# A change to a kernel

A Trainium2 kernel in Tile. Each change is traced through the code before it is run; then its result is given, and at the end why.

## The inputs

From the reference program:

~~~python
D_MODEL = 1024
BATCH = 1
SEQ = 1024
DEPTH = 1
DEC_BATCH = 8
DEC_SEQ = 1
PAST_LEN = 8192
PAGE_SIZE = 128
D_CONV = D_MODEL
CONV_A_W = 3
N_HEADS = 8
HEAD_K = 128
HEAD_V = 128
D_K = N_HEADS * HEAD_K
D_V = N_HEADS * HEAD_V
D_QKV = 2 * D_K + D_V
CONV_B_W = 4
CHUNK = 64
EPS = 1e-6
IN_SIZES = (D_CONV, D_CONV, D_CONV, D_CONV, D_QKV, D_V, N_HEADS, N_HEADS, D_MODEL, D_MODEL)
IN_COLS = sum(IN_SIZES)
kernel_name = "hybrid_shortconv_gdn_decode_step"
_drawn_inputs = setup_inputs
def setup_inputs(seed: int = 0) -> dict:
    key = jax.random.key(seed)
    ks = jax.random.split(key, 24)
    f32 = jnp.float32
    def nrm(k, shape, s):
        return jax.random.normal(k, shape, f32) * s
    dt = jnp.exp(jax.random.uniform(ks[14], (DEPTH, N_HEADS), f32, np.log(1e-3), np.log(1e-1)))
    dt_bias = dt + jnp.log(-jnp.expm1(-dt))
    return {
        "x_prompt": nrm(ks[0], (BATCH, SEQ, D_MODEL), 1.0),
        "x_sample": nrm(ks[1], (DEC_BATCH, DEC_SEQ, D_MODEL), 1.0),
        "c_prompt": nrm(ks[2], (BATCH, D_MODEL), 1.0),
        "c_sample": nrm(ks[3], (DEC_BATCH, D_MODEL), 1.0),
        "state_conv_a": nrm(ks[4], (DEPTH, DEC_BATCH, CONV_A_W - 1, D_CONV), 1.0),
        "state_conv_qkv": nrm(ks[5], (DEPTH, DEC_BATCH, CONV_B_W - 1, D_QKV), 1.0),
        "state_delta": nrm(ks[6], (DEPTH, DEC_BATCH, N_HEADS, HEAD_K, HEAD_V), 0.1),
        "ada_w": nrm(ks[7], (DEPTH, D_MODEL, 3 * D_MODEL), 0.5 * D_MODEL ** -0.5),
        "ada_b": nrm(ks[8], (DEPTH, 3 * D_MODEL), 0.01),
        "norm_pre": 1.0 + nrm(ks[9], (DEPTH, D_MODEL), 0.05),
        "w_in": nrm(ks[10], (DEPTH, D_MODEL, IN_COLS), D_MODEL ** -0.5),
        "conv_a_w": nrm(ks[11], (DEPTH, CONV_A_W, D_CONV), CONV_A_W ** -0.5),
        "conv_b_w": nrm(ks[12], (DEPTH, CONV_B_W, D_QKV), CONV_B_W ** -0.5),
        "a_log": jnp.log(jax.random.uniform(ks[13], (DEPTH, N_HEADS), f32, 1.0, 16.0)),
        "dt_bias": dt_bias,
        "onorm_w": 1.0 + nrm(ks[15], (DEPTH, HEAD_V), 0.05),
        "w_out_a": nrm(ks[16], (DEPTH, D_CONV, D_MODEL), D_CONV ** -0.5),
        "w_out_b": nrm(ks[17], (DEPTH, D_V, D_MODEL), D_V ** -0.5),
        "w_o": nrm(ks[18], (DEPTH, D_MODEL, D_MODEL), D_MODEL ** -0.5),
        "norm_post": 1.0 + nrm(ks[19], (DEPTH, D_MODEL), 0.05),
    }
def setup_inputs(seed=0):
    import zlib
    import numpy as np
    out = dict(_drawn_inputs(seed))
    spreads = {}
    factors = {'ada_b': 2.714, 'onorm_w': 6.181, 'norm_post': 3.626}
    for name, (base, spread) in spreads.items():
        noise = np.random.default_rng([zlib.crc32(name.encode()), seed]).standard_normal(out[name].shape)
        drawn = base * np.exp(spread * noise) if base else spread * noise
        out[name] = __import__('jax').numpy.asarray(drawn.astype(out[name].dtype))
    for name, factor in factors.items():
        out[name] = (out[name] * factor).astype(out[name].dtype)
    return out
~~~

## The kernel

This version passes the check below. Parts that the changes do not touch are left out, as marked.

~~~python
from contextlib import ExitStack
import concourse.bass as bass
import concourse.tile as tile
from concourse import mybir
from concourse.masks import make_identity
from concourse._compat import with_exitstack
F32 = mybir.dt.float32
F32R = mybir.dt.float32r
I32 = mybir.dt.int32
AF = mybir.ActivationFunctionType
ALU = mybir.AluOpType
PSUM = bass.MemoryType.PSUM
DRAM = bass.MemoryType.DRAM
P = 128
D = 1024
NK = 8
S = 1024
NB = 8
NT = S + NB
NH = 8
C = 128
NC = S // C
GW = 344
GROUPS = [(0, GW), (GW, GW), (2 * GW, GW)]
# ... lines 25 to 29 left out
COL_H, COL_C, COL_B, COL_Z, COL_Q, COL_K, COL_V = 0, 1024, 2048, 3072, 4096, 5120, 6144
COL_ZB, COL_BA, COL_GA, COL_GB = 7168, 8192, 8208, 9232
BIG = 1.0e30
NT4 = 6
DYN = 2048
HT = NT // 2
PW = HT // 2
NSL, NSR = 22, 7
SAME = 130.0
CROSS = 60.0
SLK = 450.0
SG = 3
RG = ((0, 344), (344, 344), (688, 336))
NAW = 8
NAH = 3
FG = (4, 1, 1, 1)
X_LEAD = 4
X_NEXT = 8
NGR = ((0, 5), (5, 9))
A_LEAD = 2
A_NEXT = 4
NDV = (0, 1, 2, 3, 4, 5, 6, 7)
HDV = ()
XDV = (0, 2, 4, 6)
WKS = (slice(0, 4), slice(4, 8))
CHV = ((0, 528), (528, 1056))
class Sched:
    def __init__(self):
        self.clk = dict.fromkeys(("V", "A", "PE", "GP", "SY", "DMA"), 0.0)
        self.cur = None
        self.chain = True
        self.table = None
        self.cold, self.run = True, 0.0
    def note(self, eng, cost, lat=0.0):
        if self.cur:
            ready = self.cur.t + (CROSS if self.cur.eng != eng else 0.0 if eng == "PE" else SAME)
        else:
            ready = self.clk["PE"] + CROSS if eng in "VA" else 0.0
        t = max(self.clk[eng], ready)
        if eng == "PE" and self.cold:
            if t > self.clk[eng] + 300.0:
                self.run = t
# ... lines 72 to 85 left out
        self.cur.t, self.cur.eng = max(self.cur.t, t), None
# ... lines 87 to 89 left out
        self.cur.t = max([self.cur.t] + [self.clk[e] for e in engs])
        self.cur.eng = None
# ... lines 92 to 138 left out
):
    nc = tc.nc
    sched = Sched()
    V, A, PE, GP, SY = (Paced(e, n, sched) for e, n in (
        (nc.vector, "V"), (nc.scalar, "A"), (nc.tensor, "PE"), (nc.gpsimd, "GP"), (nc.sync, "SY")))
    cpool = ctx.enter_context(tc.tile_pool(name="const", bufs=1, side="left"))
    wpool = ctx.enter_context(tc.tile_pool(name="weights", bufs=2, side="left"))
    dram = ctx.enter_context(tc.tile_pool(name="scratch", bufs=1, space=DRAM))
    psum = {}
    def ps_main():
        return psum["pm"].tile([P, 512], F32, tag="pm", name="pm_t")
    def ps_aux():
        return psum["pa"].tile([P, 512], F32, tag="pa", name="pa_t")
    def tt(out, a, b, op):
        V.tensor_tensor(out=out, in0=a, in1=b, op=op)
# ... lines 154 to 160 left out
    def store(out, in_):
        sched.loose()
        SY.dma_start(out=out, in_=in_)
        sched.loose(False)
    def act(out, in_, func, **kw):
        A.activation(out=out, in_=in_, func=func, **kw)
    def split(hi, lo, src):
        A.copy(out=hi, in_=src)
# ... lines 169 to 173 left out
        for _ in range(3):
# ... lines 175 to 193 left out
    GP.affine_select(out=triu, in_=ones, pattern=[[1, P]], compare_op=ALU.is_ge, fill=0.0, base=0,
                     channel_multiplier=-1)
    m_strict = cpool.tile([P, P], F32, name="m_strict")
    GP.memset(m_strict, 0.0)
    GP.affine_select(out=m_strict, in_=m_strict, pattern=[[-1, P]], compare_op=ALU.is_gt, fill=BIG, base=0,
                     channel_multiplier=1)
    m_causal = cpool.tile([P, P], F32, name="m_causal")
    GP.memset(m_causal, 0.0)
    GP.affine_select(out=m_causal, in_=m_causal, pattern=[[1, P]], compare_op=ALU.is_ge, fill=-BIG, base=0,
                     channel_multiplier=-1)
# ... lines 204 to 212 left out
    cP = cpool.tile([P, NK, 64], F32R, name="cP")
# ... lines 214 to 224 left out
    yB_s = cpool.tile([P, NH, NB], F32, name="yB_s")
    gsc = dram.tile([NC * NH, C], F32, name="gsc")
    smp = dram.tile([2, NB, NH], F32, name="smp")
    gatesc = dram.tile([9, D], F32, name="gatesc")
    sA = dram.tile([NH, NC, 4, 32, 32], F32, name="sA")
    sT = dram.tile([NH, NC, 4, 32, 32], F32, name="sT")
    gBsc = dram.tile([NK, P, NT], F32, name="gBsc")
# ... lines 232 to 237 stand in the diff
        PE.transpose(out, in_, ident[:n, :n])
    xpool = tc.alloc_tile_pool(name="xpool", bufs=1, side="right")
    xh = xpool.tile([P, NK, NT], F32R, name="xh")
    xl = xpool.tile([P, NK, NT], F32R, name="xl")
    tap_b = lambda t, w: vecs[:, 32 + w * 24 + t:33 + w * 24 + t]
    tap_a = lambda t, w: vecs2[:, w * 8 + t:w * 8 + t + 1]
    onorm = vecs2[:, 24:25]
    bg = []
    def startup(jobs):
        sp = tc.alloc_tile_pool(name="start", bufs=1, side="left")
        pb = tc.alloc_tile_pool(name="startp", bufs=1, space=PSUM)
# ... lines 249 to 251 left out
        cx = sp.tile([64, D], F32, name="cx")
        rows = sp.tile([P, P], F32, name="rows")
        rows2 = sp.tile([25, P], F32, name="rows2")
        hrow = sp.tile([P, D], F32, name="hrow")
        xs = [sp.tile([P, D], F32, name=f"xs{i}") for i in range(8)] + [cx[32:32 + NB]]
        xsT = sp.tile([P, NK, NB], F32, name="xsT")
        GP.memset(hrow, 0.0)
        V.memset(cP.bitcast(F32), 0.0)
        cT = sp.tile([P, NK, 64], F32, name="cT")
        GP.memset(cT, 0.0)
        SY.dma_start(out=cx[0:NB, :], in_=c_sample)
        SY.dma_start(out=cx[NB:9, :], in_=c_prompt)
        SY.dma_start(out=xs[8], in_=x_sample[:, 0, :])
        A.dma_start(out=rows[0:24, :], in_=ada_b[0].rearrange("(t p) -> t p", p=P))
        A.dma_start(out=rows[24:32, :], in_=norm_pre[0].rearrange("(t p) -> t p", p=P))
        A.dma_start(out=rows[32:128, :], in_=conv_b_w[0].rearrange("w (t p) -> (w t) p", p=P))
        A.dma_start(out=rows2[0:24, :], in_=conv_a_w[0].rearrange("w (t p) -> (w t) p", p=P))
        A.dma_start(out=rows2[24:25, :], in_=onorm_w)
# ... lines 270 to 276 left out
        def load_ada(i0, i1):
            for g, w, hf in units[i0:i1]:
                c0 = (D if w == 0 else 0) + 2 * g * P
                r_ = aw[g, w, hf] = sp.tile([P, 4, 256], F32, tag="aw", name="aw", bufs=NAW)
# ... lines 281 to 307 left out
        pt = bank(7)
# ... lines 309 to 311 left out
        A.copy(out=cP[:, :, 0:9], in_=cT[:, :, 0:9])
        tt(cP[:, :, 32:41], cT[:, :, 0:9], cP[:, :, 0:9].bitcast(F32), ALU.subtract)
        pt = bank(6)
# ... lines 315 to 326 left out
        def norm_gen():
# ... lines 328 to 331 left out
            for r0, r1 in NGR:
# ... lines 333 to 339 left out
                sr = ss[:, r0:r1]
# ... lines 341 to 363 left out
        parts = {}
        def split_gen():
            for g in range(4):
                for w, hf in ((0, 0), (0, 1), (1, 0), (1, 1)):
                    raw = aw[g, w, hf]
                    yield from until(("a", g, w, hf))
                    if 2 * w + hf < 4 - FG[g]:
                        yield
                        hi = sp.tile([P, 4, 256], F32R, tag="ahi", name="ahi", bufs=NAH)
                        lo = sp.tile([P, 4, 256], F32R, tag="alo", name="alo", bufs=NAH)
# ... lines 374 to 441 left out
        def mdl_gen():
            hx = {}
            for k in range(NK):
# ... lines 445 to 454 left out
                for half in range(2):
# ... lines 456 to 458 left out
                    src, a_, b_ = xb.pop((k, half)), s1[:, k, 8:9], sh[:, k, 8:9]
# ... lines 460 to 474 left out
        def main_gen():
            for k in range(NK):
# ... lines 477 to 480 left out
                _, hi, lo = wq[0]
                for ps, (g0, gn) in zip(acc, GROUPS):
                    gs = slice(g0, g0 + gn)
# ... lines 484 to 513 left out
        sched.cold = False
        return pb, acc
    def step(e):
        sched.cur = e
        sched.chain = True
# ... lines 519 to 523 left out
        sched.cur = None
        sched.chain = True
    def slot():
        for e in list(bg):
            if e.t + e.slk <= sched.clk["PE"]:
                step(e)
    def start(gen):
        bg.append(Strand(gen, sched.cur.t if sched.cur else sched.clk["PE"]))
    def finish(gen):
        for e in list(bg):
            while e in bg and e.gen is gen:
                step(e)
    def force(cond):
        n = 0
        while not cond():
            e = min(bg, key=lambda e: e.t)
            sched.clk["PE"] = max(sched.clk["PE"], e.t)
            for e in list(bg):
                if e.t <= sched.clk["PE"]:
                    t0 = e.t
                    step(e)
                    if e.t == t0:
                        e.t += 100.0
            n += 1
            assert n < 100000, "a strand never ends"
    def flag(*key):
        return lambda: flags.get(key)
    class Slots:
# ... lines 552 to 554 left out
        def extend(self, pool, tag, n, width):
            self.free += [(pool, f"{tag}{i}", width) for i in range(n)]
        def ready(self, n=1):
            return len(self.free) >= n
# ... lines 559 to 561 left out
        def get(self, name, w):
            i = min((i for i in self.free if i[2] >= w), key=lambda i: i[2])
            self.free.remove(i)
            t = i[0].tile([P, i[2]], F32, tag=i[1], name=name)
            v = t[:, :w]
            self.held[id(v)] = (i, v)
            return v
        def give(self, v):
            self.free.append(self.held.pop(id(v))[0])
    class Rows:
        def __init__(self, rows, part):
            self.rows, self.part = rows, part
        def __getitem__(self, i):
            return self.rows[i[1]][self.part][i[0], i[2]]
    def when(*conds):
        while not all(c() for c in conds):
            yield
    wq = {}
    def w_load(jobs, i):
        if i >= len(jobs):
            return
        w_ap, c0, n = jobs[i][0:3]
        raw = wpool.tile([P, NK, P], F32, tag="wraw", name="wraw", bufs=3)
        SY.dma_start(out=raw[:, :, :n], in_=w_ap[0, :, c0:c0 + n].rearrange("(k p) c -> p k c", p=P))
        wq[i] = [raw, None, None]
    def w_split(jobs, i, lo):
        if i >= len(jobs):
            return
        e, n = wq[i], jobs[i][2]
        if not lo:
            e[1] = wpool.tile([P, NK, P], F32R, tag="whi", name="whi", bufs=2)
            for ks in WKS:
                A.copy(out=e[1][:, ks, :n], in_=e[0][:, ks, :n])
        else:
            e[2] = wpool.tile([P, NK, P], F32R, tag="wlo", name="wlo", bufs=2)
            for ks in WKS:
                tt(e[2][:, ks, :n], e[0][:, ks, :n], e[1][:, ks, :n].bitcast(F32), ALU.subtract)
    def run(jobs, first, stop):
        for i in range(first, stop):
            w_ap, c0, n, src, before, evac, after = jobs[i]
            if before:
                before()
            if i + 2 < stop:
                w_load(jobs, i + 2)
            _, hi, lo = wq.pop(i)
            rh, rl = src()
            for gi, (g0, gn) in enumerate(GROUPS):
                ps = ps_main()
                for k in range(NK):
                    if isinstance(rh, Rows):
                        force(lambda: k in rh.rows)
                    PE.matmul(ps[:n, :gn], lhsT=hi[:, k, :n], rhs=rh[:, k, g0:g0 + gn], start=k == 0, stop=False)
                    PE.matmul(ps[:n, :gn], lhsT=hi[:, k, :n], rhs=rl[:, k, g0:g0 + gn], start=False, stop=False)
                    PE.matmul(ps[:n, :gn], lhsT=lo[:, k, :n], rhs=rh[:, k, g0:g0 + gn], start=False,
                              stop=k == NK - 1)
                    if k < NK - 1:
                        slot()
                    if gi == 1 and k in (1, 4) and i + 1 < stop:
                        w_split(jobs, i + 1, k == 4)
                evac(gi, g0, gn, ps)
                if gi == 2 and after:
                    after()
                slot()
# ... lines 625 to 627 left out
    jobs = []
# ... lines 629 to 632 left out
        pt = ps_aux()
# ... lines 634 to 643 left out
        SY.dma_start(out=al, in_=a_log.to_broadcast([P, NH]))
        SY.dma_start(out=db, in_=dt_bias.to_broadcast([P, NH]))
# ... lines 646 to 667 left out
        pt = ps_aux()
# ... lines 669 to 680 left out
        pt = ps_aux()
# ... lines 682 to 684 left out
        SY.dma_start(out=gsc, in_=gcr)
        act(u[:NB, 0, :], xg[:NB, 8, :], AF.Exp)
        SY.dma_start(out=smp[0], in_=u[:NB, 0, :])
        SY.dma_start(out=smp[1], in_=beta[:NB, 8, :])
        SY.dma_start(out=gbs.rearrange("p a b h -> p (a b h)"),
                     in_=smp.rearrange("a b h -> (a b h)").unsqueeze(0).to_broadcast([P, 2 * NB * NH]))
        flags["ba"] = True
    flags = {}
# ... lines 693 to 732 left out
        SY.dma_start(out=gcB, in_=gsc.rearrange("(c h) i -> h c i", h=NH)[h].unsqueeze(0).to_broadcast([P, NC, C]))
# ... lines 734 to 750 left out
        st.update(gcB=gcB, DB=DB, DA=DA)
    junk = lambda: bp.tile([P, C], F32, tag="junk", name="junk", bufs=1)
    def delta_gen(h, st):
# ... lines 754 to 764 left out
        for src, sq in ((0, ssk), (1, ssq)):
# ... lines 766 to 791 left out
        for half in range(2):
# ... lines 793 to 799 left out
            for c2 in (2 * half, 2 * half + 1):
                pt = ps_aux().rearrange("p (c n) -> p c n", c=2)
                for i in range(2):
                    cs = slice((2 * c2 + i) * C - half * 512, (2 * c2 + i + 1) * C - half * 512)
# ... lines 804 to 826 left out
        SY.dma_start(out=Tt, in_=sA[h].rearrange("c b r j -> (c b) r j"))
        t_at, sched.cur.t = sched.cur.t, t_kk
        vp = bp.tile([P, NC, C], F32, tag="vp", name="vp", bufs=2)
        for half in range(2):
# ... lines 831 to 845 left out
        sched.cur.t = max(sched.cur.t, t_at)
# ... lines 847 to 858 left out
        SY.dma_start(out=sT[h].rearrange("c b r j -> (c b) r j"), in_=Tt)
# ... lines 860 to 862 left out
        SY.dma_start(out=Tn, in_=sT[h].rearrange("c b r j -> (b r) c j"))
# ... lines 864 to 876 left out
        for p in range(2):
            b1 = slice(64 * p, 64 * p + 32)
            b2 = slice(64 * p + 32, 64 * p + 64)
# ... lines 880 to 884 left out
        for p in (0, 1):
            b1 = slice(64 * p, 64 * p + 32)
            b2 = slice(64 * p + 32, 64 * p + 64)
# ... lines 888 to 901 left out
        pt = ps_aux().rearrange("p (c j) -> p c j", j=64)
        for c in range(NC):
            PE.matmul(pt[0:64, c, :], lhsT=DB[64:128, c, 0:64], rhs=U[64:128, c, 64:128], start=True, stop=True)
        A.copy(out=Qs[0:64], in_=pt[0:64])
        flags[("inv", h)] = True
        yield
        pt = ps_aux().rearrange("p (c j) -> p c j", j=64)
        for c in range(NC):
            PE.matmul(pt[0:64, c, :], lhsT=T11[:, c, :], rhs=Qs[0:64, c, :], start=True, stop=True)
        A.copy(out=U[0:64, :, 64:128], in_=pt[0:64])
# ... lines 912 to 918 left out
        for c in range(NC):
            cs = slice(c * C, (c + 1) * C)
# ... lines 921 to 962 left out
        yb = on_
        for half in range(2):
# ... lines 965 to 976 left out
        st = {}
# ... lines 978 to 999 left out
        st = {}
# ... lines 1001 to 1009 left out
        st = {}
# ... lines 1011 to 1060 left out
    def sample_gen(h):
# ... lines 1062 to 1066 left out
        SY.dma_start(out=s0, in_=state_delta[0, :, h].rearrange("b d e -> d b e"))
        kk, qq = qs_s[:, h, :, 0], qs_s[:, h, :, 1]
# ... lines 1069 to 1073 left out
        pt = ps_aux()
# ... lines 1075 to 1084 left out
        tt(ks, kk, rk_, ALU.mult)
# ... lines 1086 to 1091 left out
        pq = ps_aux()
# ... lines 1093 to 1096 left out
        pqv = pq[:, 0:2 * NB].rearrange("p (n t) -> p n t", t=2)
        r, t_ = sm("r"), sm("t")
        o_ = os_all[:, h, :]
        tt(r, pqv[:, :, 0], fk, ALU.mult)
        tt(r, v_s[:, h, :], r, ALU.subtract)
        tt(r, r, be_, ALU.mult)
        tt(o_, pqv[:, :, 1], fq, ALU.mult)
# ... lines 1104 to 1110 stand in the diff
        rT = bp.tile([NB, P], F32, tag="sm_rT", name="sm_rT")
        V.tensor_copy(out=rT, in_=pt[:NB, 0:P])
        SY.dma_start(out=rsc[h], in_=rT)
        rB = rB_.rearrange("p (b e) -> p b e", e=C)
        SY.dma_start(out=rB, in_=rsc[h].unsqueeze(0).to_broadcast([P, NB, C]))
        yield
        for b in range(NB):
# ... lines 1118 to 1121 left out
        store(n_delta_s[0, :, h].rearrange("b d e -> d b e"), s0)
        T4.give(s0_)
        T4.give(rB_)
        flags["smp", h] = True
    def sample_norm_gen():
        while not flags.get(("smp", NH - 1)):
# ... lines 1128 to 1133 left out
        pt = ps_aux()
# ... lines 1135 to 1139 left out
        store(yBsc[:, :, S:NT].rearrange("h p n -> p h n"), yB_s)
    def conv_state_gen(branch):
        if branch == "b":
            SY.dma_start(out=n_conv_qkv_s[0, :, 0:2, :], in_=state_conv_qkv[0, :, 1:3, :])
            which = (last_q, 11, 24, n_conv_qkv_p, n_conv_qkv_s, 2)
        else:
            SY.dma_start(out=n_conv_a_s[0, :, 0, :], in_=state_conv_a[0, :, 1, :])
            which = (last_a, 10, NK, n_conv_a_p, n_conv_a_s, 1)
        for src, n, nt, o_p, o_s, row in (which,):
            for t0 in range(0, nt, 4):
                pt = ps_aux()
                for t in range(4):
                    transpose(pt[:n, t * P:(t + 1) * P], src[:, t0 + t, :])
                while not T4.ready():
                    yield
                lq = T4.get("lq", 512)
                A.copy(out=lq[:n], in_=pt[:n, :])
                cs = slice(t0 * P, (t0 + 4) * P)
                store(o_p[0, 0, :, cs], lq[0:n - NB, :])
                store(o_s[0, :, row, cs], lq[n - NB:n, :])
                T4.give(lq)
                yield
    def rowgate_gen():
        for c0, n in RG:
            pt = ps_aux()
            for k in range(NK):
                yield from when(lambda: T4.ready(2))
                r_, v_ = T4.get("rg_r", NT), T4.get("rg", NT)
                raw, hi, lo = r_[:, 0:n], v_[:, 0:n].bitcast(F32R), v_[:, GW:GW + n].bitcast(F32R)
                SY.dma_start(out=raw, in_=ada_w[0, k * P:(k + 1) * P, 2 * D + c0:2 * D + c0 + n])
                yield
                A.copy(out=hi, in_=raw)
                yield
                tt(lo, raw, hi.bitcast(F32), ALU.subtract)
                yield
                PE.matmul(pt[:64, 0:n], lhsT=cP[:, k, :], rhs=hi, start=k == 0, stop=False)
                PE.matmul(pt[:64, 0:n], lhsT=cP[:, k, :], rhs=lo, start=False, stop=k == NK - 1)
                T4.give(v_)
                T4.give(r_)
            yield from when(lambda: T4.ready())
            v_ = T4.get("rg_g", NT)
            g, ab, npw = (v_[:9, i * GW:i * GW + n] for i in range(3))
            SY.dma_start(out=ab, in_=ada_b[:, 2 * D + c0:2 * D + c0 + n].to_broadcast([9, n]))
            SY.dma_start(out=npw, in_=norm_post[:, c0:c0 + n].to_broadcast([9, n]))
            yield
            A.copy(out=g, in_=pt[32:41, 0:n])
            tt(g, g, pt[0:9, 0:n], ALU.add)
            tt(g, g, ab, ALU.add)
            tt(g, g, npw, ALU.mult)
            store(gatesc[:, c0:c0 + n], g)
            T4.give(v_)
            yield
    def hook(i, f):
        w_ap, c0, n, src, before, evac, after = jobs[i]
        jobs[i] = (w_ap, c0, n, src, (lambda: (before() if before else None, f())), evac, after)
    gates = [(COL_GB, t, gBsc) for t in range(NK)] + [(COL_GA, t, gAsc) for t in range(NK)]
    for h in range(NH):
        i0 = len(jobs)
        st_h = head_jobs(h)
        if h:
            hook(i0, lambda h=h: start(sample_gen(h - 1)))
        for g in gates[2 * h:2 * h + 2]:
            gate_job(*g)
        zb_job(h, st_h)
    iga = len(jobs)
    pools = {}
    T = {}
    for t in range(SG):
        branch_a_jobs(t)
    hook(iga, lambda: (start(sample_gen(NH - 1)), start(sample_norm_gen()), start(conv_state_gen("b"))))
    unit = [-2]
    made, blocks = {}, {}
    PROD = ("P1", "P2", "P6", "P7", "P4", "P5", "P3")
    ACOL = (COL_H, COL_C, COL_B, COL_Z)
# ... lines 1214 to 1261 stand in the diff
        def halves(b, k, v):
            if k % 2 == 0:
                yield from when(lambda: T4.ready(2))
                out[b].append((T4.get("thi", NT), T4.get("tlo", NT)))
            hi, lo = (part(v_, k).bitcast(F32R) for v_ in out[b][-1])
            A.copy(out=hi, in_=v)
            yield
            tt(lo, v, hi.bitcast(F32), ALU.subtract)
            if k == 3:
                blocks[b] = [v_ for p_ in zip(*out[b]) for v_ in p_]
            yield
        for k in range(4):
            yield from when(lambda: T4.ready(3))
            a, b = fa[k], fb[k] = T4.get("qa", NT), T4.get("qb", NT)
            if k % 2 == 0:
                t1[k // 2] = T4.get("q1", NT)
# ... lines 1278 to 1281 left out
            t_ = part(t1[k // 2], k)
            tt(t_, a[:, HT:NT], a[:, 0:HT], ALU.subtract)
            tt(a[:, HT:NT], b[:, HT:NT], a[:, HT:NT], ALU.subtract)
            yield
            tt(b[:, HT:NT], b[:, HT:NT], t_, ALU.subtract)
# ... lines 1287 to 1289 left out
        for b, src in (("T3", fa), ("T4", fb)):
# ... lines 1291 to 1294 left out
        for i in range(2):
            hi, lo = (x_[:, 2 * i:2 * i + 2, HT:NT] for x_ in (xh, xl))
# ... lines 1297 to 1303 left out
    def operand(p, k, half):
        o = half * PW
        if p in ("P6", "P7", "P4"):
            parts = blocks[{"P6": "T2", "P7": "T3", "P4": "T4"}[p]]
            o += (k % 2) * HT
            return [parts[2 * i + k // 2][:, o:o + PW].bitcast(F32R) for i in range(2)]
        k0, o0 = {"P1": (0, 0), "P2": (4, 0), "P5": (0, HT), "P3": (4, HT)}[p]
        return [x_[:, k0 + k, o0 + o:o0 + o + PW] for x_ in (xh, xl)]
    def finish_group(t, tiles):
# ... lines 1313 to 1317 left out
        V.tensor_copy(out=last_a[:, t, 2:10], in_=c[:, S:NT])
        hv = hist_a[:, t, :].rearrange("p (b w) -> p b w", w=2)
        yield
        for w in (1, 0):
            d = 2 - w
            stt(h[:, d:S], c[:, 0:S - d], tap_a(t, w), h[:, d:S], ALU.mult, ALU.add)
            stt(h[:, S:NT], hv[:, :, w], tap_a(t, w), h[:, S:NT], ALU.mult, ALU.add)
            yield
        T4.give(c)
        tt(h, h, b, ALU.mult)
        T4.give(b)
        act(z, z, AF.Silu)
        yield
        tt(h, h, z, ALU.mult)
        store(yAsc[t], h)
# ... lines 1333 to 1356 stand in the diff
                        ps = banks[4 * (n % 2) + 2 * q + half]
                        for k in range(4):
                            xh_, xl_ = operand(p, k, half)
                            PE.matmul(ps[:, :PW], lhsT=whi[:, 4 * q + k, :], rhs=xh_, start=k == 0, stop=False)
                            PE.matmul(ps[:, :PW], lhsT=whi[:, 4 * q + k, :], rhs=xl_, start=False, stop=False)
# ... lines 1362 to 1383 stand in the diff
        T4.extend(alloc("m", "left"), "sl", NSL, NT)
        raw = {}
        for g in (weight_load(raw), weight_gen(raw), block_gen()):
            start(g)
    def products_next():
        unit[0] = -1
    isp = len(jobs)
    hook(isp - 3, to_products)
    hook(isp - 1, products_next)
    def load_rows(key, ysc):
        for k in range(NK):
            yield from when(lambda: T4.ready(3))
            raw, hi, lo = (T4.get(n_, NT) for n_ in ("yraw", "yhi", "ylo"))
            SY.dma_start(out=raw, in_=ysc[k])
            yield
            A.copy(out=hi.bitcast(F32R), in_=raw)
            yield
            tt(lo.bitcast(F32R), raw, hi, ALU.subtract)
            T4.give(raw)
# ... lines 1403 to 1409 stand in the diff
    def sig_gen(dst, src):
        SY.dma_start(out=dst, in_=src)
        yield
        act(dst, dst, AF.Sigmoid)
    sigs = {}
# ... lines 1415 to 1438 stand in the diff
            raw, lo, hi = (T4.get(n_, D) for n_ in ("wor", "wol", "woh"))
            SY.dma_start(out=raw, in_=w_o[0, t * P:(t + 1) * P, :])
            yield
            A.copy(out=hi.bitcast(F32R), in_=raw)
            yield
            tt(lo.bitcast(F32R), raw, hi, ALU.subtract)
            T["wo", t] = (hi.bitcast(F32R), lo.bitcast(F32R))
            T4.give(raw)
            yield
    ioa = len(jobs)
    for t in range(NK):
# ... lines 1450 to 1458 stand in the diff
            tt(T["mrg"][:, t, gs], T["mrg"][:, t, gs], sg[:, gs], ALU.add)
            if gi == 2:
# ... lines 1461 to 1466 stand in the diff
    bp = tc.alloc_tile_pool(name="bpool", bufs=1, side="left")
    raws = [bp.tile([P, CW], F32, name=f"raw{i}") for i in range(2)]
    for r_ in raws:
        GP.memset(r_[:, 0:3], 0.0)
    U = bp.tile([P, NC, C], F32, name="U")
    T11 = bp.tile([64, NC, 64], F32, name="T11")
    GP.memset(U, 0.0)
    GP.memset(T11, 0.0)
    for gi, (g0, gn) in enumerate(GROUPS):
        jobs[0][5](gi, g0, gn, acc[gi])
    pb.release()
    psum["pa"] = tc.alloc_tile_pool(name="pa", bufs=4, space=PSUM)
    psum["pm"] = tc.alloc_tile_pool(name="pm", bufs=4, space=PSUM)
    jobs[0][6]()
    wb_ = T4.get("wbh", NK * 48)
    wbh = wb_.rearrange("p (k n) -> p k n", n=48).bitcast(F32R)
    V.memset(wbh.bitcast(F32), 0.0)
    A.copy(out=wbh[:, :, 0:16], in_=wba)
    tt(wbh[:, :, 32:48], wba, wbh[:, :, 0:16].bitcast(F32), ALU.subtract)
    ba_ = T4.get("ba", NT)
    ba = ba_[:48]
    wq.pop(0)
    w_load(jobs, 2)
    for g0, gn in GROUPS:
        ps = ps_main()
        for k in range(NK):
            PE.matmul(ps[:48, :gn], lhsT=wbh[:, k, :], rhs=xh[:, k, g0:g0 + gn], start=k == 0, stop=False)
            PE.matmul(ps[:48, :gn], lhsT=wbh[:, k, :], rhs=xl[:, k, g0:g0 + gn], start=False, stop=k == NK - 1)
            slot()
        A.copy(out=ba[:, g0:g0 + gn], in_=ps[:48, :gn])
    T4.give(wb_)
# ... lines 1498 to 1504 stand in the diff
    gtp, gts = S_.get("gtp", D), S_.get("gts", D)[:NB]
    SY.dma_start(out=gtp, in_=gatesc[NB:9, :].to_broadcast([P, D]))
    SY.dma_start(out=gts, in_=gatesc[0:NB, :])
    order = [8] + list(range(8))
    pre = {}
    def prep(j):
        i = order[j]
        n = P if i < 8 else NB
        xr = S_.get("xr", D)
        SY.dma_start(out=xr[:n], in_=x_prompt[0, i * P:(i + 1) * P, :] if i < 8 else x_sample[:, 0, :])
        if i == 8:
            held = []
            mh = ml = cP[:, :, 0:40]
            for ks in (slice(0, 7), slice(7, 8)):
                split(cP[:, ks, 0:NB], cP[:, ks, 32:40], mrg[:, ks, S:NT])
        else:
            held = [S_.get("mh", D), S_.get("ml", D)]
            mh, ml = (v.bitcast(F32R).rearrange("p (k c) -> p k c", c=P) for v in held)
            split(mh[:, :, :n], ml[:, :, :n], mrg[:, :, i * P:i * P + n])
        pre[j] = (i, n, xr, mh, ml, held + [xr])
    prep(0)
    for j in range(9):
        i, n, xr, mh, ml, held = pre.pop(j)
        po = [ps_main(), ps_main()]
# ... lines 1529 to 1533 left out
        for half in range(2):
# ... lines 1535 to 1544 left out
            if i == 8:
                lo_ = sq_[:NB, 512:1024]
# ... lines 1547 to 1560 left out
        for half in range(2):
# ... lines 1562 to 1580 left out
def kernel(**inputs):
# ... lines 1582 to 1586 left out
    for name in _INS:
        a = _np.ascontiguousarray(inputs[name])
        arrays[f"in_{name}_dram"] = a
        args.append(nc.dram_tensor(f"in_{name}_dram", a.shape, mybir.dt.from_np(a.dtype), kind="ExternalInput").ap())
    for i, shape in enumerate(_OUTS):
        args.append(nc.dram_tensor(f"out_{i}_dram", shape, F32, kind="ExternalOutput").ap())
# ... lines 1593 to 1596 left out
~~~

## The check

Each version is built for the chip and then run in the instruction-level simulator with its race detector on. The run must end, and the outputs must be finite and agree with the reference within bounds. A version can fail by a data race, a semaphore race, a deadlock, NaN or inf, wrong values, a read of memory that it has not written, or a refusal by the build. The simulator fills memory that was never written with NaN and refuses most reads of bytes that still belong to an earlier tile. Tile gives a tile its slot at its first write; tiles of one tag take their slots in the order in which the code first writes them, while other ready work may be reordered; a deadlock over slots is found when the kernel is built.

## Change 1, to the kernel above

~~~diff
--- before.py
+++ after.py
@@ -232,6 +232,7 @@
     gAsc = dram.tile([NK, P, NT], F32, name="gAsc")
     yAsc = dram.tile([NK, P, NT], F32, name="yAsc")
     yBsc = dram.tile([NH, P, NT], F32, name="yBsc")
+    txs = dram.tile([2, 2, 4, P, NT], F32R, name="txs")
     rsc = dram.tile([NH, NB, P], F32, name="rsc")
     def transpose(out, in_):
         n = in_.shape[0]
@@ -1104,7 +1105,7 @@
         tt(t_, qk, r, ALU.mult)
         tt(o_, o_, t_, ALU.add)
         yield
-        sched.cur.t += 1500.0
+        sched.cur.t += 4000.0
         yield
         pt = ps_aux()
         transpose(pt[:NB, 0:P], r)
@@ -1214,48 +1215,104 @@
     def alloc(key, side):
         pools[key] = tc.alloc_tile_pool(name=key, bufs=1, side=side)
         return pools[key]
+    UNITS = [(t, p, 0) for t in range(SG, NK) for p in PROD] + [("B", p, g) for p in PROD for g in range(2)]
     def weight_load(raw):
-        for t in range(SG, NK):
+        for key in list(range(SG, NK)) + ["B"]:
+            w, n = (w_out_b, 2) if key == "B" else (w_in, 1)
             for odd, half in ((0, 0), (0, 1), (1, 0), (1, 1)):
-                yield from when(lambda: len(raw) < 5, lambda: T4.ready())
-                v = T4.get("wr", D)
-                for q in range(2):
-                    c0 = ACOL[2 * q + odd] + t * P
-                    SY.dma_start(out=v[:, q * 512:(q + 1) * 512].rearrange("p (k c) -> p k c", c=P),
-                                 in_=w_in[0, half * 512:(half + 1) * 512, c0:c0 + P].rearrange("(k p) c -> p k c", p=P))
-                raw[t, odd, half] = v
-                yield
+                for g in range(n):
+                    yield from when(lambda: len(raw) < 4 * n, lambda: T4.ready())
+                    v = T4.get("wr", D)
+                    for q in range(2):
+                        c0 = (4 * g + 2 * q + odd) * P if n == 2 else ACOL[2 * q + odd] + key * P
+                        SY.dma_start(out=v[:, q * 512:(q + 1) * 512].rearrange("p (k c) -> p k c", c=P),
+                                     in_=w[0, half * 512:(half + 1) * 512, c0:c0 + P]
+                                     .rearrange("(k p) c -> p k c", p=P))
+                    raw[key, odd, half, g] = v
+                    yield
     def weight_gen(raw):
-        n = 0
-        def drop(i):
-            T4.give(raw.pop(i))
-        for t in range(SG, NK):
-            a11, a12, a21, a22 = ((t, o, hf) for o in range(2) for hf in range(2))
-            for p in PROD:
-                src = {"P1": a11, "P2": a12, "P6": a11, "P7": a21, "P4": a22, "P5": None, "P3": a12}[p]
-                yield from when(lambda: unit[0] >= n - 1, lambda: src is None or src in raw)
-                hi_ = wpool.tile([P, NK, P], F32R, tag="whi", name="whi", bufs=2)
-                lo_ = wpool.tile([P, NK, P], F32R, tag="wlo", name="wlo", bufs=2)
-                hi, lo = (v.rearrange("p k c -> p (k c)") for v in (hi_, lo_))
-                v = raw[src] if src else sum_
-                A.copy(out=hi, in_=v)
-                yield
-                tt(lo, v, hi.bitcast(F32), ALU.subtract)
-                made[t, p] = (hi_, lo_)
-                n += 1
-                yield
-                if p == "P2":
-                    yield from when(lambda: a22 in raw and a21 in raw)
-                    s_ = wpool.tile([P, NK, P], F32, tag="wraw", name="wsum", bufs=3)
-                    sum_ = s_.rearrange("p k c -> p (k c)")
-                    tt(sum_, raw[a21], raw[a22], ALU.add)
+        sums = {}
+        for n, (key, p, g) in enumerate(UNITS):
+            a11, a12, a21, a22 = ((key, o, hf, g) for o in range(2) for hf in range(2))
+            src = {"P1": a11, "P2": a12, "P6": a11, "P7": a21, "P4": a22, "P5": None, "P3": a12}[p]
+            yield from when(lambda: unit[0] >= n - 1, lambda: src is None or src in raw)
+            hi_ = wpool.tile([P, NK, P], F32R, tag="whi", name="whi", bufs=2)
+            lo_ = wpool.tile([P, NK, P], F32R, tag="wlo", name="wlo", bufs=2)
+            hi, lo = (v.rearrange("p k c -> p (k c)") for v in (hi_, lo_))
+            v = raw[src] if src else sums.pop(g)
+            A.copy(out=hi, in_=v)
+            yield
+            tt(lo, v, hi.bitcast(F32), ALU.subtract)
+            made[key, p, g] = (hi_, lo_)
+            yield
+            if p == "P2":
+                yield from when(lambda: a22 in raw and a21 in raw)
+                s_ = wpool.tile([P, NK, P], F32, tag="wraw", name="wsum", bufs=3)
+                s_ = sums[g] = s_.rearrange("p k c -> p (k c)")
+                tt(s_, raw[a21], raw[a22], ALU.add)
+                yield
+                tt(raw[a21], raw[a11], raw[a21], ALU.subtract)
+                tt(raw[a11], s_, raw[a11], ALU.subtract)
+                yield
+                tt(raw[a12], raw[a12], raw[a11], ALU.subtract)
+            elif p in ("P6", "P7", "P4", "P3"):
+                T4.give(raw.pop(src))
+    def park_gen():
+        for k in range(4):
+            yield from when(lambda: T4.ready(2))
+            a, b = T4.get("pa_", NT), T4.get("pb_", NT)
+            SY.dma_start(out=a, in_=yBsc[k])
+            SY.dma_start(out=b, in_=yBsc[4 + k])
+            yield
+            a1, a2, b1, b2 = a[:, 0:HT], a[:, HT:NT], b[:, 0:HT], b[:, HT:NT]
+            tt(a1, a2, a1, ALU.subtract)
+            tt(a2, b2, a2, ALU.subtract)
+            yield
+            tt(b2, b2, a1, ALU.subtract)
+            tt(b1, b1, b2, ALU.subtract)
+            yield
+            for r, v in enumerate((a, b)):
+                yield from when(lambda: T4.ready(2))
+                hi, lo = T4.get("phi", NT), T4.get("plo", NT)
+                A.copy(out=hi.bitcast(F32R), in_=v)
+                yield
+                tt(lo.bitcast(F32R), v, hi, ALU.subtract)
+                T4.give(v)
+                store(txs[r, 0, k].bitcast(F32), hi)
+                store(txs[r, 1, k].bitcast(F32), lo)
+                T4.give(hi)
+                T4.give(lo)
+                yield
+        parked.append(True)
+    parked = []
+    yblk = {}
+    def yblock_gen():
+        lo_half, hi_half = slice(0, HT), slice(HT, NT)
+        pairs = lambda v: v.rearrange("p (k n) -> p k n", k=2)
+        for p in PROD:
+            yield from when(lambda: len(yblk) < 3)
+            yblk[p] = parts = []
+            for kk in (0, 2):
+                if p in ("P1", "P2", "P3"):
+                    yield from when(lambda: T4.ready(3))
+                    raw, hi, lo = (T4.get(n_, NT) for n_ in ("yraw", "thi", "tlo"))
+                    k0 = kk if p == "P1" else 4 + kk
+                    SY.dma_start(out=pairs(raw), in_=yBsc[k0:k0 + 2, :, hi_half if p == "P3" else lo_half]
+                                 .rearrange("k p n -> p k n"))
                     yield
-                    tt(raw[a21], raw[a11], raw[a21], ALU.subtract)
-                    tt(raw[a11], sum_, raw[a11], ALU.subtract)
+                    A.copy(out=hi.bitcast(F32R), in_=raw)
                     yield
-                    tt(raw[a12], raw[a12], raw[a11], ALU.subtract)
-                elif p in ("P6", "P7", "P4", "P3"):
-                    drop(src)
+                    tt(lo.bitcast(F32R), raw, hi, ALU.subtract)
+                    T4.give(raw)
+                else:
+                    yield from when(lambda: T4.ready(2), lambda: parked)
+                    hi, lo = T4.get("thi", NT), T4.get("tlo", NT)
+                    r, cs = {"P6": (1, hi_half), "P7": (0, hi_half), "P4": (1, lo_half), "P5": (0, lo_half)}[p]
+                    for part, v in enumerate((hi, lo)):
+                        GP.dma_start(out=pairs(v).bitcast(F32R),
+                                     in_=txs[r, part, kk:kk + 2, :, cs].rearrange("k p n -> p k n"))
+                parts.append((hi, lo))
+                yield
     def block_gen():
         part = lambda v, k: v[:, (k % 2) * HT:(k % 2) * HT + HT]
         fa, fb, t1, out = {}, {}, {}, {b: [] for b in ("T2", "T3", "T4")}
@@ -1333,24 +1390,18 @@
         T4.give(z)
         T4.give(h)
     def products():
+        start(park_gen())
         banks = [ps_main() for _ in range(4)] + [ps_aux() for _ in range(4)]
         n = 0
         for t in range(SG, NK):
             tiles = [T4.take("acc", NT) for _ in range(4)]
             for p in PROD:
                 blk = {"P6": "T2", "P7": "T3", "P4": "T4", "P5": "T1"}.get(p)
-                force(lambda: (t, p) in made and (blk is None or blk in blocks))
+                force(lambda: (t, p, 0) in made and (blk is None or blk in blocks))
                 unit[0] += 1
-                whi, wlo = made.pop((t, p))
-                if t == NK - 1:
-                    if p == "P6":
-                        start(load_rows("yb", yBsc))
-                    elif p == "P5":
-                        w_load(jobs, iob)
-                        w_load(jobs, iob + 1)
-                    elif p == "P3":
-                        w_split(jobs, iob, False)
-                        w_split(jobs, iob, True)
+                whi, wlo = made.pop((t, p, 0))
+                if t == NK - 1 and p == "P6":
+                    start(yblock_gen())
                 for q in range(2):
                     ta, tb = tiles[2 * q:2 * q + 2]
                     for half in range(2):
@@ -1362,22 +1413,72 @@
                             PE.matmul(ps[:, :PW], lhsT=wlo[:, 4 * q + k, :], rhs=xh_, start=False, stop=k == 3)
                             if k < 3:
                                 slot()
-                        c1, c2 = (slice(o + half * PW, o + half * PW + PW) for o in (0, HT))
-                        C11, C12, C21, C22 = ta[:, c1], ta[:, c2], tb[:, c1], tb[:, c2]
-                        v = ps[:, :PW]
-                        if p == "P1":
-                            A.copy(out=C11, in_=v)
-                            A.copy(out=C12, in_=v)
-                        for out, in_ in {"P1": (), "P2": ((C11, C11),), "P6": ((C12, C12),), "P7": ((C22, C12),),
-                                         "P4": ((C21, C22),), "P5": ((C22, C22), (C12, C12)),
-                                         "P3": ((C12, C12),)}[p]:
-                            tt(out, v, in_, ALU.add)
+                        evacuate(p, ps[:, :PW], ta, tb, half)
                         slot()
                 n += 1
                 if t == NK - 1 and p in ("P6", "P7", "P4"):
                     for v in blocks.pop(blk):
                         T4.give(v)
             start(finish_group(t, tiles))
+    def evacuate(p, v, ta, tb, half):
+        c1, c2 = (slice(o + half * PW, o + half * PW + PW) for o in (0, HT))
+        C11, C12, C21, C22 = ta[:, c1], ta[:, c2], tb[:, c1], tb[:, c2]
+        if p == "P1":
+            A.copy(out=C11, in_=v)
+            A.copy(out=C12, in_=v)
+        for out, in_ in {"P1": (), "P2": ((C11, C11),), "P6": ((C12, C12),), "P7": ((C22, C12),),
+                         "P4": ((C21, C22),), "P5": ((C22, C22), (C12, C12)), "P3": ((C12, C12),)}[p]:
+            tt(out, v, in_, ALU.add)
+    gated = {}
+    def gate_gen(t):
+        yield from when(lambda: T4.ready())
+        sg = T4.get("sg", NT)
+        SY.dma_start(out=sg, in_=gBsc[t])
+        yield
+        act(sg, sg, AF.Sigmoid)
+        yield
+        tt(T["mrg"][:, t, :], T["mrg"][:, t, :], sg, ALU.mult)
+        T4.give(sg)
+    def gate_start(t):
+        gated[t] = gate_gen(t)
+        start(gated[t])
+    def products_b():
+        xpool.release()
+        mrg = T["mrg"] = alloc("mrg", "right").tile([P, NK, NT], F32, name="mrg")
+        T4.extend(alloc("m2", "right"), "sr", NSR, NT)
+        banks = [ps_main() for _ in range(4)] + [ps_aux() for _ in range(4)]
+        for p in PROD:
+            for g in range(2):
+                force(lambda: ("B", p, g) in made and len(yblk.get(p, ())) == 2)
+                unit[0] += 1
+                whi, wlo = made.pop(("B", p, g))
+                if p == "P4" and g:
+                    start(load_rows("ya", yAsc))
+                elif p == "P3" and not g:
+                    w_load(jobs, ioa)
+                    w_load(jobs, ioa + 1)
+                elif p == "P3":
+                    w_split(jobs, ioa, False)
+                    w_split(jobs, ioa, True)
+                for q in range(2):
+                    i = 2 * g + q
+                    for half in range(2):
+                        ps = banks[2 * i + half]
+                        for k in range(4):
+                            o = (k % 2) * HT + half * PW
+                            xh_, xl_ = (v[:, o:o + PW].bitcast(F32R) for v in yblk[p][k // 2])
+                            PE.matmul(ps[:, :PW], lhsT=whi[:, 4 * q + k, :], rhs=xh_, start=k == 0, stop=False)
+                            PE.matmul(ps[:, :PW], lhsT=whi[:, 4 * q + k, :], rhs=xl_, start=False, stop=False)
+                            PE.matmul(ps[:, :PW], lhsT=wlo[:, 4 * q + k, :], rhs=xh_, start=False, stop=k == 3)
+                            if k < 3:
+                                slot()
+                        evacuate(p, ps[:, :PW], mrg[:, 2 * i], mrg[:, 2 * i + 1], half)
+                        slot()
+                    if p in ("P5", "P3"):
+                        gate_start(2 * i + (p == "P5"))
+            for hl in yblk.pop(p):
+                for v in hl:
+                    T4.give(v)
     def to_products():
         drain_bg()
         bp.release()
@@ -1403,7 +1504,7 @@
             rows[key][k] = (hi.bitcast(F32R), lo.bitcast(F32R))
             held[key] += [hi, lo]
             yield
-    rows, held = {"ya": {}, "yb": {}}, {"ya": [], "yb": []}
+    rows, held = {"ya": {}}, {"ya": []}
     def drop_rows(key):
         for v in held[key]:
             T4.give(v)
@@ -1415,24 +1516,6 @@
     def sig_start(key, dst, src):
         sigs[key] = sig_gen(dst, src)
         start(sigs[key])
-    def to_out_b():
-        xpool.release()
-        T["mrg"] = alloc("mrg", "right").tile([P, NK, NT], F32, name="mrg")
-        T4.extend(alloc("m2", "right"), "sr", NSR, NT)
-        start(rowgate_gen())
-        start(conv_state_gen("a"))
-    iob = len(jobs)
-    for t in range(NK):
-        def ob_evac(gi, g0, gn, ps, t=t):
-            finish(sigs[t])
-            gs = slice(g0, g0 + gn)
-            tt(T["mrg"][:, t, gs], ps[:, :gn], T["mrg"][:, t, gs], ALU.mult)
-        jobs.append((w_out_b, t * P, P, lambda: [Rows(rows["yb"], i) for i in range(2)], None, ob_evac,
-                     (lambda: drop_rows("yb")) if t == NK - 1 else None))
-    hook(iob, to_out_b)
-    for t in range(NK):
-        hook(iob + t, lambda t=t: sig_start(t, T["mrg"][:, t, :], gBsc[t]))
-    hook(iob + 2, lambda: start(load_rows("ya", yAsc)))
     def wo_gen():
         for t in range(NK):
             yield from when(lambda: T4.ready(3))
@@ -1450,9 +1533,10 @@
         st = {}
         def oa_before(t=t, st=st):
             st["sg"] = T4.take("sg", NT)
-            sig_start(NK + t, st["sg"], gAsc[t])
+            sig_start(t, st["sg"], gAsc[t])
         def oa_evac(gi, g0, gn, ps, t=t, st=st):
-            finish(sigs[NK + t])
+            finish(sigs[t])
+            finish(gated[t])
             gs = slice(g0, g0 + gn)
             sg = st["sg"]
             tt(sg[:, gs], ps[:, :gn], sg[:, gs], ALU.mult)
@@ -1461,6 +1545,7 @@
                 T4.give(sg)
         jobs.append((w_out_a, t * P, P, lambda: [Rows(rows["ya"], i) for i in range(2)], oa_before, oa_evac,
                      (lambda: drop_rows("ya")) if t == NK - 1 else None))
+    hook(ioa, lambda: (start(conv_state_gen("a")), start(rowgate_gen())))
     hook(ioa + 1, lambda: start(wo_gen()))
     pb, acc = startup(jobs)
     T4 = Slots(alloc("t4", "left"), "t4", NT4, CY)
@@ -1498,7 +1583,8 @@
     start(ba_gen())
     run(jobs, 1, isp)
     products()
-    run(jobs, isp, len(jobs))
+    products_b()
+    run(jobs, ioa, len(jobs))
     force(lambda: all(("wo", t) in T for t in range(NK)))
     mrg, S_ = T["mrg"], T4
     tp = tc.alloc_tile_pool(name="tail", bufs=2, side="right")
~~~

### Trace

1. The diff, in order.
 - `txs`: new DRAM tile [2,2,4,P,NT], F32R.
 - `sample_gen`: a pacing number goes from 1500 to 4000.
 - `weight_load`/`weight_gen`: keys gain "B" and g; the raw limit becomes `4 * n`; `sums` sits in tag wraw.
 - `park_gen`, `yblock_gen`: new strands on T4 slots, `yBsc` and `txs`.
 - `products`: starts park, then yblock at t=7 P6; `evacuate` is split out.
 - `gate_gen`, `products_b`: w_out_b now runs as seven block products into `mrg`, on all 8 PSUM banks.
 - `to_out_b` and the `iob` jobs go away. `rowgate_gen` and `conv_state_gen("a")` move to `ioa`.
 - `oa_evac` also finishes `gated[t]`.

2. Pacing. `sched.cur.t += 4000.0` changes only the emission order of ready work. The following transpose of `r` still comes after its writes in that strand.

3. Algebra of the data side. With a=[B11|B12] and b=[B21|B22], park computes a1=B12-B11 (T1), a2=B22-B12 (T3), b2=B22-T1 (T2), b1=B21-T2 (T4, sign reversed). The yblock map is P6→(1,hi)=T2, P7→(0,hi)=T3, P4→(1,lo)=T4, P5→(0,lo)=T1. P1 reads tiles 0-3 lo, P2 reads 4-7 lo, P3 reads 4-7 hi. All match `operand`.

4. Weight side. `s_`=A21+A22, a21 becomes A11-A21, a11 becomes s-A11, a12 becomes A12-S2. Evacuation gives C11=P1+P2, C12=P1+P6+P5+P3, C22=P1+P6+P7+P5, C21=P1+P6+P7+P4, where T4's reversed sign makes the plus right. In P5, C22 and C12 are updated separately. The column `(4g+2q+odd)*P` is output tile 2i+odd with i=2g+q, the same as `mrg[:, 2*i]` and `mrg[:, 2*i+1]`.

5. Is a raw weight changed before its last plain use? For g=0, P1 and P2 are split first, then a21, a11 and a12 change. g=1 has its own raws. A22 is used plain at P4 and given back there. For P7, "src" is a21, already S3. Loader limit: 8 raws for B are exactly four quarters times two g, so P2's wait for a21 and a22 can be met. For integer keys the limit of 4 also holds all four quarters.

6. wpool tags. wraw has 3 slots: sums g0 and g1, then job ioa and job ioa+1. Loads come at `p == "P3" and not g`, after `("B","P3",0) in made`. The weight strand made that after splitting P5 for both g, so both sums were already read. whi/wlo have 2 slots: at P3 g=1 `w_split` wants the slot of (B,P3,0), whose matmuls are already emitted. No cycle of slots.

7. T4 slots. `T4.get("ba", NT)` shows the first 6 are wide enough; with 22 there are 28. At t=7: blocks 12, B raws 8, acc 4, park 4: 28. An older group's 4 come back through `finish_group` while forced. After block release: acc 4, raws 8, yblk 12, park 4: 28 again. `products_b` adds 7: 35. With ya at most 17, yblk at most 12 and raws at most 4 it stays within 33. yblock waits for `parked` while holding only P1 and P2, and park never waits for yblock. That wait is satisfiable.

8. Does `finish(gated[t])` spin on a missing slot? It steps one strand only. At P3's end yblk has 4, ya at most 17, so `ready()` is true for gates; each returns its slot. `wo_gen` starts only one job later. The spin does not arise.

9. DMA legality. `store(txs[...].bitcast(F32), hi)` is F32 to F32 on SY. The load goes `GP.dma_start(out=pairs(v).bitcast(F32R), in_=txs[...])`. The Trainium skill's DMA page says a float32r source is read as float32, so a float32r destination always casts, and casts belong to GpSimd. The issuing engine is right. Neither side touches PSUM; pairs of 516 columns fill 1032.

10. Order through DRAM. `txs` writes are emitted before `parked.append(True)`, and the reads follow that condition, so Tile sees the write first. The `yBsc` writers are drained by `drain_bg()` in `to_products`, before park starts. For "ya" row 7, `finish_group(7)` starts before `products_b`, and "ya" starts at P4 g=1, nine units later. Each unit is 48 matmuls of 258 columns, so the group has tens of microseconds. This rests on pacing, yet with a wide margin.

11. PSUM. All 8 banks are new tiles; the old banks' last readers are emitted. No strand in `products_b` calls `ps_aux`: conv and rowgate were moved later, to `ioa`, for which this placement fits. Each product has its own start flag and distinct bank per i and half, reused only after `evacuate`. The `xpool.release()` follows block creation and the last `operand` reads.

12. Gates. tb is complete after P5 and ta after P3; `gate_start(2 * i + (p == "P5"))` matches. The old order was product times sigmoid, then the A addition; now `finish(gated[t])` comes before `tt(T["mrg"]..., ADD)`. The result is the same.

13. Moved rowgate. Does it finish before `SY.dma_start(out=gtp, in_=gatesc[NB:9, :]...)`? Between the run and that read the printed lines force only `("wo", t)`. Rowgate has 24 chunks, each a load, copy, subtract and matmuls, perhaps 3 to 4 microseconds apiece, plus three endings. The oa phase is 8 jobs of 72 matmuls of 344 columns, near 85 microseconds, plus rowgate's own matmuls and waits for "ya" rows. The two lengths are comparable. The costs in `Paced` are left out, so the end cannot be fixed. An unfinished strand would leave columns of `gatesc` unwritten at the read.

14. Slots in that phase: ya 16, wo 16 plus one raw, sg 1. At wo's last step 30+3 leaves 2, enough for rowgate to move and return. No lock.

15. Weighing. Algebra, slots, banks, dtypes and DRAM order close. The riskiest new place is rowgate's end against the `gatesc` read; only pacing carries it, and failure there would be a read of unwritten memory. No printed line proves it late. The forecast is a pass with that reservation; the riskiest new access, the `txs` reload, is closed by `lambda: parked`.

Verdict before the run: it passes the check (chance of passing: 62 in 100).

### Result

The version produced NaN or inf.

~~~text
NonfiniteError: gatesc_105 has 2688 nan elements, 32.8125%
~~~

## Trying a fix

Step 13 found it. The message's 2688 elements are 336 columns in 8 rows, and 32.8125% is 2688 of 8192: `gatesc[0:NB, :]` lacks the last `RG` group `(688, 336)`. The repair must end every open strand before the reads of `gatesc` and `prep`'s writes into `cP`.

~~~diff
--- before.py
+++ after.py
@@ -1586,5 +1586,5 @@
     products_b()
     run(jobs, ioa, len(jobs))
-    force(lambda: all(("wo", t) in T for t in range(NK)))
+    force(lambda: not bg)
     mrg, S_ = T["mrg"], T4
     tp = tc.alloc_tile_pool(name="tail", bufs=2, side="right")
~~~

`force(lambda: not bg)` steps `rowgate_gen`, `conv_state_gen("a")` and `wo_gen` to their ends, so all three groups of `gatesc` are stored before its reads are emitted and `cP` keeps its values until then. With the "ya" rows returned, 35 slots less 16 for wo suffice. The remaining risk is a strand that never ends, which the assert would stop, or a fault in the new products that this one hid. Neither is visible, so a pass is likely. Chance of passing: 85 in 100.

The patched version passed the check.

The run confirms that the strands end under `force(lambda: not bg)` and that `gatesc` is complete; the patched version was not run on a chip. It cures the fault and keeps the change. "must end every open strand" is false: the reads and `prep` need only `rowgate_gen` ended. The removed line's condition, every `("wo", t)` in `T`, still holds, because `wo_gen` ends as well. Row 7 of `yAsc` still reaches `load_rows` by pacing and could take a flag.

## Why change 1 failed

The deciding rule comes from the code: a started strand is done only if something steps it to its end. Tile can order a read only after a write emitted before it; for the missing store it has no dependency to enforce. A chip would be harmed too, since the gates would take stale DRAM. The kernel before the change had the same unguarded read; `to_out_b` started `rowgate_gen` ahead of all sixteen output jobs, so pacing alone carried it there as well.

The trace in hindsight. Step 13 reached the fault, yet step 15 let "No printed line proves it late" count towards a pass. It should have asked which line proves the strand finished; none of the printed ones does, and the change leaves eight jobs after the start instead of sixteen.

Step 14 is wrong. Capacity is 6 + 22 + 7 = 35. At wo's last tile, with the "ya" rows still held, 16 for ya, 14 for earlier wo, 3 in work and 1 for `sg` make 34, leaving 1. Its "30+3 leaves 2" omits `sg`. `rowgate_gen` needs `T4.ready(2)`, so it stalls there until the raw slot returns. That is no deadlock, but it is delay on a strand with no guard.

The trace also missed that `prep(0)` overwrites columns of `cP`, which a late `rowgate_gen` would still use in its matmuls. Step 15's "DRAM order close" is also false: step 10 left row 7 of `yAsc` to pacing. Step 7's second count is wrong too: `yblock_gen` takes slots for P6 only after `parked`, when `park_gen` has given its own back, so 12 for yblk and 4 for park are never held together. That error does not decide the result.

To carry over. When a change starts a background generator later, or removes jobs that ran beside it, look for the line that forces its last store before the first read of that tensor. If only elapsed pacing stands between them, treat the read as unprotected, count the slots the generator competes for, and check that nothing overwrites its inputs first.
